# A change to a kernel

A Trainium2 kernel in raw Bass. Each change is traced through the code before it is run; then its result is given, and at the end why.

## The inputs

From the reference program:

~~~python
D_MODEL = 2048
BATCH = 1
SEQ = 256
DEPTH = 2
HEAD_DIM = 128
A_HEADS = 6
A_HALF = HEAD_DIM // 2
A_WIDTH = A_HEADS * HEAD_DIM
B_HEADS = 6
B_WIDTH = B_HEADS * HEAD_DIM
B_Q_RANK = 512
B_KV_RANK = 256
IDX_HEADS = 16
IDX_DIM = 64
TOPK_MAX = 256
C_GROUPS = 4
C_GROUP_DIM = 128
C_WIDTH = C_GROUPS * C_GROUP_DIM
CHUNK = 128
MIX_WIDTH = A_WIDTH + B_WIDTH + C_WIDTH
IN_SIZES = (A_WIDTH, A_WIDTH, A_WIDTH, B_Q_RANK, B_KV_RANK, IDX_DIM, IDX_HEADS, C_WIDTH, C_WIDTH)
IN_COLS = sum(IN_SIZES)
MEM_LEN = 256
X_HEADS = 4
X_DIM = 128
FFN_HIDDEN = ((-(-8 * D_MODEL // 3) + 255) // 256) * 256
REL_BUCKETS = 32
REL_MAX_DIST = 128
REL_HEADS = A_HEADS + B_HEADS
Q_BLOCK = 128
EPS = 1e-6
DEPTH_2 = 1
HEAD_DIM_2 = 64
N_Q_HEADS = D_MODEL // 128
N_KV_HEADS = 4
Q_PER_KV = N_Q_HEADS // N_KV_HEADS
ATTN_W = N_Q_HEADS * HEAD_DIM_2
KV_W = N_KV_HEADS * HEAD_DIM_2
WINDOW = 128
BLOCK = 128
SSM_W = D_MODEL // 2
GROUP = 16
N_GROUPS = SSM_W // GROUP
STATE = 64
NORM_EPS = 1e-6
def setup_inputs(seed=0):
    out = dict(first_inputs(seed))
    for name, value in second_inputs(seed + 1).items():
        if name != "x":
            out[name + "_2"] = value
    return out
def setup_inputs(seed=0):
    import zlib
    import numpy as np
    out = dict(_drawn_inputs(seed))
    spreads = {}
    factors = {'c_ln_g': 2.932,
     'c_ln_b': 6.368,
     'norm_w_2': 8.0,
     'q_norm_w_2': 8.0,
     'k_norm_w_2': 8.0,
     'sinks_2': 8.0,
     'A_re_2': 64.0,
     'A_im_2': 64.0,
     'log_dt_2': 64.0,
     'B_re_2': 64.0,
     'B_im_2': 64.0,
     'C_re_2': 64.0,
     'C_im_2': 64.0,
     'b_glu_2': 53.093}
    for name, (base, spread) in spreads.items():
        noise = np.random.default_rng([zlib.crc32(name.encode()), seed]).standard_normal(out[name].shape)
        drawn = base * np.exp(spread * noise) if base else spread * noise
        out[name] = __import__('jax').numpy.asarray(drawn.astype(out[name].dtype))
    for name, factor in factors.items():
        out[name] = (out[name] * factor).astype(out[name].dtype)
    return out
~~~

## The kernel

This version passes the check below. Parts that the changes do not touch are left out, as marked.

~~~python
import math
from contextlib import ExitStack
import concourse.bass as bass
import numpy as np
from concourse import mybir
F32 = mybir.dt.float32
F32R = mybir.dt.float32r
ALU = mybir.AluOpType
ACT = mybir.ActivationFunctionType
AX = mybir.AxisListType
P = 128
D = 2048
KD = D // P
T = 256
NT = T // P
L = 2
# ... lines 17 to 19 left out
FF = 5632
# ... lines 21 to 23 left out
KU = 2
W = 512
SLOTS = 4
# ... lines 27 to 30 left out
        self.name, self.kchunks, self.width, self.form = name, kchunks, width, form
        self.unit, self.index = unit, index
        self.ku = KU * W // width if name in PACKED else KU
        self.units = kchunks // self.ku
        self.parity, self.turn = index % 2, index // 2
        self.end = unit + self.units
        self.blocks = width // P
def plan(specs):
    groups, unit = {}, 0
    for n, (name, kchunks, width, form) in enumerate(specs):
        groups[name] = Group(name, kchunks, width, form, unit, n)
# ... lines 42 to 44 left out
NJ = FF // W
START = [(f"mem_{a}{l}", KD, W, form) for l in range(L) for a, form in (("k", "C"), ("v", "T"))]
MG, MU = plan(START)
LAYER = [("cq", KD, W, "T"), ("ckv", KD, 336, "T"), ("qk0", KD, W, "C"), ("qi0", 4, W, "C"), ("uv1", 2, 256, "T"),
# ... lines 49 to 59 left out
LG, LU = plan(LAYER)
LN = len(LAYER)
NARROW = {g.unit + n: g.width for g in LG.values() if g.name not in PACKED and g.width < W for n in range(g.units)}
SECOND = [("q0", KD, W, "T"), ("q1", KD, W, "T"), ("kv", KD, W, "T"), ("u0", KD, W, "C"), ("u1", KD, W, "C")]
# ... lines 64 to 73 left out
SG, SU = plan(SECOND)
# ... lines 75 to 79 left out
    units = [("unit", g, n) for g in groups for n in range(g.units)]
# ... lines 81 to 87 left out
MIX_ORDER = (2, 0, 1, 3)
# ... lines 89 to 100 left out
    for tag, at, pitch, late in (("b", ends["uk1"] + 2, 2.7, (1, 2, 3, 4)),
                                 ("a", ends["va1"] - 2.4, 2, (1, 1.35, 2.35, 3.35))):
# ... lines 103 to 135 left out
LTP = numbered(LTURNS)
NTP = len(LTP)
NCT = 8
# ... lines 139 to 176 left out
STP = numbered(STURNS + ([] if len(STURNS) % 2 == 0 else ["end"]))
# ... lines 178 to 185 left out
class Pos:
    def __init__(self, layer, turn=None):
        self.layer, self.turn = layer, turn
    def n(self, kind, count):
        per, step, before = COUNTS[kind] if isinstance(kind, str) else (kind, 0, 0)
        if self.layer is None:
            return count
        value = self.layer * per + (before + count)
        return value if self.turn is None or not step else self.turn * step + value
# ... lines 195 to 205 left out
SC, _at = {}, 0
for _name, _n in [("norm_w", KD), ("mem_g", L * KD), ("q_w", 1), ("k_w", 1), ("b_glu", KD), ("skip", NCT),
                  ("A_re", 32), ("A_im", 32), ("log_dt", 32), ("halves", 2)]:
    SC[_name] = slice(_at, _at + _n)
    _at += _n
NSC = _at
TOEP = 384
NQ = 16
def build(nc, stream, x, mem, params, rows, post_g, sparams, sinks, onehot, rel, b_rows, c_pack, out,
          toep_scratch, mem_scratch, turn_scratch, map_scratch, b_scratch, u_scratch):
    ctx = ExitStack()
    with ctx:
        place = [nc.sbuf_base + (-nc.sbuf_base) % 512]
        base = place[0]
        ctx.enter_context(nc.sbuf_tensor("arena", [P, (nc.sbuf_usable_end - base) // 4 - 16], F32))
# ... lines 221 to 228 left out
        hi = [sb(f"hi{s}", [P, KU, W], F32R) for s in range(SLOTS)]
        lo = [sb(f"lo{s}", [P, KU, W], F32R) for s in range(SLOTS)]
        h = sb("h", [P, NT, D])
        x_at = place[0]
        xh = sb("xh", [P, KD, T], F32R)
        xl = sb("xl", [P, KD, T], F32R)
# ... lines 235 to 248 left out
        spar = sb("spar", [P, NSC])
# ... lines 250 to 266 left out
        cq = sb("cq", [P, NT, W])
# ... lines 268 to 347 left out
        acc = [ctx.enter_context(nc.psum_tensor(f"acc{n}", [P, NT, W], F32)) for n in range(2)]
        tp = [ctx.enter_context(nc.psum_tensor(f"tp{n}", [P, 4, T], F32)) for n in range(2)]
        accC = [a[:, :, :].rearrange("p a (b t) -> p (a b) t", t=T) for a in acc]
        def sem(name):
            return ctx.enter_context(nc.semaphore(name))
        raw_loaded = [sem(f"raw_loaded{s}") for s in range(SLOTS)]
        hi_done = sem("hi_done")
        split_done = sem("split_done")
        unit_used = sem("unit_used")
        acc_read = [sem(f"acc_read{n}") for n in range(2)]
        tp_full = sem("tp_full")
        tp_read = [sem(f"tp_read{n}") for n in range(2)]
# ... lines 360 to 376 left out
        par_loaded = sem("par_loaded")
# ... lines 378 to 381 left out
        h_quads = sem("h_quads")
# ... lines 383 to 385 left out
        out_squares = sem("out_squares")
        first_tile = sem("first_tile")
        out_sums = sem("out_sums")
# ... lines 389 to 394 stand in the diff
        y_taken = sem("y_taken")
        first_squares = sem("first_squares")
        rs_spread = sem("rs_spread")
# ... lines 398 to 427 left out
        par2_loaded = sem("par2_loaded")
# ... lines 429 to 495 left out
        def part_of(slot, g, k):
            if g.name in PACKED:
                return flat(slot)[:, k * g.width:(k + 1) * g.width]
            return slot[:, k, 0:g.width]
        def width_of(pos, u):
            return NARROW.get(u, W) if pos.layer in range(L) else W
        def pcol(name, n=0):
            return par[:, PC[name].start + n:PC[name].start + n + 1]
# ... lines 504 to 506 left out
        def see_turn(eng, pos, turn):
            eng.wait_ge(tp_full, pos.n("turn", turn + 1))
            return tp[turn % 2]
# ... lines 510 to 545 left out
        def _(sp):
# ... lines 547 to 561 left out
        def _(pe):
            def product(pos, g, a_h, a_l, only=None, quad_ready=None, unit_ready=None, also_read=None):
                a = (accC if g.form == "C" else acc)[g.parity]
                for n in range(g.units) if only is None else (only,):
                    if n == 0:
                        pe.wait_ge(acc_read[g.parity], pos.n("acc", g.turn + 1))
                        if also_read is not None:
                            also_read()
                    if unit_ready is not None:
                        unit_ready(n)
                    if quad_ready is not None and n % 2 == 0:
                        quad_ready(n // 2)
                    s = (g.unit + n) % SLOTS
                    pe.wait_ge(split_done, pos.n("unit", g.unit + n + 1 + SLOTS))
                    for k in range(g.ku):
                        c = n * g.ku + k
                        first, final = c == 0, c == g.kchunks - 1
                        high, low = part_of(hi[s], g, k), part_of(lo[s], g, k)
                        if g.form == "T":
                            for t in range(NT):
                                o = a[:, t, 0:g.width]
                                ah, al = a_h[:, c, t * P:(t + 1) * P], a_l[:, c, t * P:(t + 1) * P]
                                nc.tensor.matmul(o, ah, high, start=first, stop=False)
                                nc.tensor.matmul(o, ah, low, start=False, stop=False)
                                last = nc.tensor.matmul(o, al, high, start=False, stop=final)
                        else:
                            for b in range(g.blocks):
                                o = a[:, b, :]
                                wh, wl = hi[s][:, k, b * P:(b + 1) * P], lo[s][:, k, b * P:(b + 1) * P]
                                nc.tensor.matmul(o, wh, a_h[:, c, :], start=first and b % 2 == 0, stop=False,
                                                 skip_group_check=True)
                                nc.tensor.matmul(o, wh, a_l[:, c, :], start=False, stop=False, skip_group_check=True)
                                last = nc.tensor.matmul(o, wl, a_h[:, c, :], start=False, stop=final,
                                                        skip_group_check=True)
                    last.then_inc(unit_used, 1)
            def last_product(pos, g, a_h, a_l, also_read=None):
                early = g.units - 2
# ... lines 599 to 601 left out
                for t in range(NT):
                    for n in range(early, g.units):
                        if n == 0 and t == 0:
                            pe.wait_ge(acc_read[g.parity], pos.n("acc", g.turn + 1))
# ... lines 606 to 608 left out
                        if t == 0:
                            pe.wait_ge(split_done, pos.n("unit", g.unit + n + 1 + SLOTS))
                        for k in range(KU):
                            c = n * KU + k
                            ah, al = a_h[:, c, t * P:(t + 1) * P], a_l[:, c, t * P:(t + 1) * P]
# ... lines 614 to 617 left out
                        if t == NT - 1:
                            last.then_inc(unit_used, 1)
                    if t == 0:
                        last.then_inc(first_tile, 1)
            def transposes(pos, turn, blocks, begins=True, ends=True):
# ... lines 623 to 625 left out
                if ends:
                    last.then_inc(tp_full, 1)
            def norm(pos, k, tag, turns):
# ... lines 629 to 641 left out
            def raw_norm(pos, k, tag, turns):
                def tile(o, q, t):
                    for c in range(4):
                        last = nc.tensor.transpose(o[:, c, t * P:(t + 1) * P],
                                                   h[:, t, (4 * q + c) * P:(4 * q + c + 1) * P], ident[:, :])
                    return last
                def quad(q):
                    o = take_turn(pe, pos, turns[f"{tag}{q}"])
                    for t in range(NT):
                        pe.wait_ge(h_quads, pos.n(24, 8 * k + 2 * q + t + 1))
# ... lines 652 to 672 stand in the diff
                    if n == 3:
                        last_product(pos, LG[f"{tag}{n}"], a_h, a_l, also_read=squared)
                    else:
                        product(pos, LG[f"{tag}{n}"], a_h, a_l, quad_ready=None if n else quad_ready,
                                also_read=squared)
            pe.sem_inc(unit_used, SLOTS)
            pe.wait_ge(const_ready, 1)
            pos = Pos(None)
            def mem_quad(q):
# ... lines 682 to 687 left out
                last.then_inc(tp_full, 1)
            def mem_ready(n):
# ... lines 690 to 692 left out
                if n == 2:
                    pe.wait_ge(start_loaded, 32)
                    pe.wait_ge(acc_read[1], 1)
# ... lines 696 to 703 left out
            for n in range(MG["mem_v0"].units):
                product(pos, MG["mem_v0"], xh, xl, only=n)
                if n == 4:
                    pe.wait_ge(mem_spread, 1)
                    for t in range(NT):
                        transposes(pos, MTP[f"rsb{t}"], [(0, 0, rs_wide[:, t, :])])
            for n in range(MG["mem_k1"].units):
                product(pos, MG["mem_k1"], xh, xl, only=n, quad_ready=lambda q: pe.wait_ge(mem_split, q + 1))
# ... lines 712 to 724 stand in the diff
                            product(pos, g, cqh, cql, only=n)
                        else:
                            product(pos, g, ckh, ckl, only=n)
# ... lines 728 to 738 left out
                    elif step == "ix":
# ... lines 740 to 749 left out
                        last.then_inc(tp_full, 1)
                    elif step == "bL":
# ... lines 752 to 761 left out
                        last.then_inc(tp_full, 1)
                    elif step == "aL":
# ... lines 764 to 774 left out
                        last.then_inc(tp_full, 1)
# ... lines 776 to 780 left out
                    elif step == "bV":
# ... lines 782 to 791 left out
                        last.then_inc(tp_full, 1)
                    elif step == "aV":
# ... lines 794 to 806 left out
                        last.then_inc(tp_full, 1)
# ... lines 808 to 813 left out
                    elif step == "c":
# ... lines 815 to 817 left out
                        for t in range(NT):
                            for g in range(4):
                                w = PC["c_w"].start + g * P
                                last = nc.tensor.matmul(o[:, g, t * P:(t + 1) * P], cv[:, t, g * P:(g + 1) * P],
# ... lines 822 to 828 stand in the diff
                for i in range(NT):
                    o = take_turn(pe, pos, LTP[f"xL{i}"])
                    for hd in range(HX):
# ... lines 832 to 835 left out
                    last.then_inc(tp_full, 1)
                values = acc[LG["xq"].parity]
                for i in range(NT):
# ... lines 839 to 847 left out
                    last.then_inc(tp_full, 1)
                for i in range(NT):
# ... lines 850 to 852 left out
                            for b in range(NT):
                                last = nc.tensor.matmul(values[:, i, hd * P:(hd + 1) * P], vm[:, b, hd * P:(hd + 1) * P],
                                                        xz[i][:, hd, b * P:(b + 1) * P], start=b == 0, stop=b == 1)
# ... lines 856 to 862 stand in the diff
                                                   for c in range(4) for t in range(NT)])
                def down(pos, j):
                    after_turn(pe, pos, LTP[f"h{j}"])
                    for n in range(4):
                        if n == 3 and j == NJ - 2:
                            across(pos, NJ - 1)
                        product(pos, LG[f"down{j}_{n}"], hTh, hTl)
                def hidden(pos, j):
                    product(pos, LG[f"gate{j}"], xh, xl)
# ... lines 872 to 878 stand in the diff
                        hidden(Pos(layer, turn), j)
                for j in (NJ - 2, NJ - 1):
                    hidden(pos, j)
                after_turn(pe, pos, LTP[f"h{NJ - 1}"])
                for n in range(3):
# ... lines 884 to 891 stand in the diff
                transposes(pos, STP[f"rsb{t}"], [(0, 0, rs_wide2[:, t, :])])
            product(pos, SG["kv"], xh, xl)
            for step, *at in SMIX:
                if step == "unit":
                    g, n = at
                    if g is SG["ap0"] and n == 0:
# ... lines 898 to 909 left out
                elif step == "wL":
# ... lines 911 to 920 left out
                    last.then_inc(tp_full, 1)
# ... lines 922 to 926 left out
                elif step == "wV":
# ... lines 928 to 937 left out
                    last.then_inc(tp_full, 1)
# ... lines 939 to 986 left out
            def before(self, pos, g, n, limit):
                while self.next < min(g.unit + n + 1 + self.LEAD, limit):
                    self.split(pos, self.next)
                    self.next += 1
# ... lines 991 to 993 left out
        def _(act):
            def split(pos, u):
                s = u % SLOTS
                act.wait_ge(raw_loaded[s], pos.n("raw", 16 * (u // SLOTS + 1)))
                act.wait_ge(unit_used, pos.n("unit", u + 1))
                w = width_of(pos, u)
                nc.scalar.activation(hi[s][:, :, 0:w], raw[s][:, :, 0:w], ACT.Copy).then_inc(hi_done, 1)
            units = Splitter(split)
            def copy_group(pos, g, out, func=ACT.Copy):
# ... lines 1003 to 1005 left out
                nc.scalar.activation(out, a, func).then_inc(acc_read[g.parity], 1)
            def scaled_group(pos, g, out, func=ACT.Copy):
# ... lines 1008 to 1011 left out
                last.then_inc(acc_read[g.parity], 1)
# ... lines 1013 to 1019 left out
            def across_high(pos, tag, turns, gain, g):
                for q in range(4):
                    if q >= 2:
                        units.before(pos, g, 2 * q - 4, g.end)
                    o = see_turn(act, pos, turns[f"{tag}{q}"])
                    for c in range(4):
                        last = nc.scalar.activation(xh[:, 4 * q + c, :], o[:, c, :], ACT.Copy, scale=gain(4 * q + c))
                    last.then_inc(x_hi, 1)
            def norm(pos, k, tag, turns, gain, src, g):
# ... lines 1029 to 1035 stand in the diff
                    for c in range(4):
                        last = nc.scalar.activation(xh[:, 4 * q + c, :], o[:, c, :], ACT.Copy, scale=gain(4 * q + c))
                        if c % 2:
                            last.then_inc(x_pair, 1)
                squares_in(pos, h, k)
            def squares_out(pos, branch, groups, added=False):
                for n, g in enumerate(groups):
                    a = acc[g.parity]
                    if n == 3:
                        units.before(pos, g, g.units + (not added) - units.LEAD, LU + SLOTS)
                        act.wait_ge(first_tile, pos.n(3, branch + 1))
# ... lines 1047 to 1054 left out
                    for t in range(NT):
# ... lines 1056 to 1063 left out
                        elif not added and n < 3 and t == 1:
                            hold(act, y_taken, pos.n(6, 3 * branch + n + 1), passed)
                        act.drain()
                        last = nc.scalar.activation(junk[:, 0:W], y[:, t, n * W:(n + 1) * W] if added else a[:, t, :],
                                                    ACT.Square, scale=D ** -0.5, accum_out=pss[:, t, n:n + 1])
                        if n == 3:
                            last.then_inc(out_squares, 1)
                        elif not added and t == 0:
# ... lines 1072 to 1078 stand in the diff
                for c in range(heads):
                    z = lg[k % 2][:, c, 0:S]
                    last = nc.scalar.activation(z, z, ACT.Exp, bias=nmx[k % 2][:, c:c + 1],
                                                accum_out=sm[k % 2][:, c:c + 1])
                last.then_inc(exp_ready, 1)
            act.dma_start(spar[:, :], sparams).then_inc(par2_loaded, 16)
# ... lines 1085 to 1089 left out
            act.wait_ge(par2_loaded, 16)
            mem_g = lambda l, c: spar[:, SC["mem_g"].start + l * KD + c:SC["mem_g"].start + l * KD + c + 1]
            for q in range(4):
                units.before(pos, MG["mem_k0"], (-3, -2, -1, 1)[q], MU)
                if q == 3:
                    act.wait_ge(toep_full, 1)
                    nc.scalar.activation(toep[:, :], acc[1][0:12, 0, 0:TOEP], ACT.Copy).then_inc(toep_copied, 1)
# ... lines 1097 to 1108 left out
            for q in range(4):
# ... lines 1110 to 1113 left out
                act.wait_ge(unit_used, g.unit + 2 * q + 2 + SLOTS)
# ... lines 1115 to 1117 left out
            def mem_values(l):
# ... lines 1119 to 1122 left out
                for t in range(NT):
                    last = nc.scalar.activation(memkv[:, l, 1, t * W:(t + 1) * W], a[:, t, :], ACT.Copy,
                                                scale=rs[:, t:t + 1])
                last.then_inc(acc_read[g.parity], 1)
            mem_values(0)
            units.before(pos, MG["mem_k1"], 1, MU)
            nc.scalar.activation(sw[:, 0, :], spar[:, SC["log_dt"]], ACT.Exp).then_inc(ssm_exp, 1)
# ... lines 1130 to 1140 left out
            for layer in range(L):
# ... lines 1142 to 1147 left out
                for step, *at in MIX:
# ... lines 1149 to 1195 left out
                    elif step == "ix":
# ... lines 1197 to 1202 left out
                        nc.scalar.activation(lg[n % 2][:, :, 0:P * (i + 1)], o[:, :, 0:P * (i + 1)], ACT.Relu,
                                             scale=float(64 ** -0.5)).then_inc(tp_read[LTP[f"ix{i}_{b}"] % 2], 1)
# ... lines 1205 to 1312 left out
                else:
                    act.dma_start(craw[:, :, :, :].rearrange("p m s w -> p (m s w)"), c_pack).then_inc(craw_loaded, 16)
                    for j in range(1, NJ):
# ... lines 1316 to 1321 left out
                        if makes:
                            if c == 0:
                                act.wait_ge(maps_made, 1)
                            for half in range(2):
                                units.before(pos, LG[f"gate{j}"], 2 * half, LU + SLOTS)
                                act.drain()
                                for b in range(2 * half, 2 * half + 2):
                                    n = 4 * c + b
                                    nc.scalar.activation(turn_a[:, b, :], iota[:, :], ACT.Copy, scale=ssm[:, 3, n:n + 1])
                                    last = nc.scalar.activation(turn_b[:, b, :], iota[:, :], ACT.Identity,
                                                                scale=ssm[:, 5, n:n + 1], bias=round_)
# ... lines 1333 to 1412 left out
            for step, *at in SMIX:
# ... lines 1414 to 1442 left out
                elif step == "head_turns":
                    for n in range(2):
                        o = see_turn(act, pos, STP[f"tq{n}"])
                        for m in range(2):
                            rows_ = slice(64 * m, 64 * m + 64)
                            last = nc.scalar.activation(QP[rows_, 4 * n:4 * n + 4, m, :], o[rows_, :, :], ACT.Copy,
                                                        scale=q_w[rows_, :])
# ... lines 1450 to 1491 left out
                elif step == "b_spread":
# ... lines 1493 to 1495 left out
                    for q in range(2):
                        at_ = SC["halves"].start + q
                        last = nc.scalar.activation(wide[:, :, 64 * q:64 * q + 64], b_part[:, :, :], ACT.Copy,
                                                    scale=spar[0:96, at_:at_ + 1])
# ... lines 1500 to 1524 left out
            for n in range(2):
# ... lines 1526 to 1533 left out
                last.then_inc(acc_read[g.parity], 1)
# ... lines 1535 to 1547 left out
        def _(dve):
            def split(pos, u):
                s = u % SLOTS
                dve.wait_ge(hi_done, pos.n("unit", u + 1))
                w = width_of(pos, u)
                nc.vector.tensor_tensor(lo[s][:, :, 0:w], raw[s][:, :, 0:w], hi[s][:, :, 0:w].bitcast(F32),
                                        ALU.subtract).then_inc(split_done, 1)
            units = Splitter(split)
            def norm(pos, k, tag, turns, gain, src, g, keep=None):
                for t in range(NT):
                    dve.wait_ge(in_roots, pos.n("norm", NT * k + t + 1))
# ... lines 1559 to 1561 left out
                for q in range(4):
                    if q >= 2:
                        units.before(pos, g, 2 * q - 4, g.end)
                    dve.wait_ge(x_hi, pos.n("hi", HIS.get(f"{tag}{q}", q) + 1))
                    o = tp[turns[f"{tag}{q}"] % 2]
                    if keep is not None:
                        nc.vector.tensor_copy(keep[:, 4 * q:4 * q + 4, :], o[:, :, :])
                    for c in range(4):
                        last = nc.vector.scalar_tensor_tensor(xl[:, 4 * q + c, :], o[:, c, :], gain(4 * q + c),
                                                              xh[:, 4 * q + c, :].bitcast(F32), ALU.mult, ALU.subtract)
# ... lines 1572 to 1578 stand in the diff
                    dve.drain()
                    nc.vector.tensor_scalar(psum_, psum_, EPS, None, ALU.add).then_inc(out_sums, 1)
                for n, g in enumerate(groups):
                    if n == 3:
                        if not add:
                            units.before(pos, g, g.units + 1 - units.LEAD, LU + SLOTS)
# ... lines 1585 to 1597 left out
                    if not add and n < 3:
                        nc.vector.tensor_tensor(part[:, 1, :], a[:, 1, :], row_gain, ALU.mult).then_inc(y_taken, 1)
                        dve.wait_ge(first_squares, pos.n(6, 3 * k + n + 1))
                        nc.vector.tensor_tensor(part[:, 0, :], a[:, 0, :], row_gain, ALU.mult)\
                          .then_inc(acc_read[g.parity], 1)
                    elif not add:
# ... lines 1604 to 1609 left out
                        nc.vector.tensor_tensor(part[:, 1, :], a[:, 1, :], row_gain, ALU.mult)\
                          .then_inc(acc_read[g.parity], 1)
                    elif n < 2:
                        nc.vector.tensor_tensor(part, part, a[:, :, :], ALU.add).then_inc(acc_read[g.parity], 1)
                        dve.wait_ge(out_squares, pos.n(15, 5 * k + n + 1))
                        nc.vector.tensor_tensor(part, part, gains(n), ALU.mult)
                    elif n == 2:
                        nc.vector.tensor_tensor(part[:, 0, :], part[:, 0, :], a[:, 0, :], ALU.add).then_inc(y_third, 1)
                        nc.vector.tensor_tensor(part[:, 1, :], part[:, 1, :], a[:, 1, :], ALU.add)\
                          .then_inc(acc_read[g.parity], 1)
                    else:
                        nc.vector.tensor_tensor(part[:, 0, :], part[:, 0, :], a[:, 0, :], ALU.add).then_inc(y_half, 1)
                        first_sums()
                        units.before(pos, g, g.units - units.LEAD, LU + SLOTS)
                        see_group(dve, pos, g)
                        nc.vector.tensor_tensor(part[:, 1, :], part[:, 1, :], a[:, 1, :], ALU.add).then_inc(y_half, 1)
# ... lines 1626 to 1633 stand in the diff
                for q in (0, 1):
                    cols = slice(q * W, (q + 1) * W)
                    nc.vector.scalar_tensor_tensor(h[:, t, cols], y[:, t, cols], prs[:, t:t + 1], h[:, t, cols],
# ... lines 1637 to 1652 stand in the diff
                            dve.wait_ge(x_pair, pos.n(24, 8 * k + 2 * q + c // 2 + 1))
                        last = nc.vector.scalar_tensor_tensor(xl[:, 4 * q + c, :], o[:, c, :], gain(4 * q + c),
                                                              xh[:, 4 * q + c, :].bitcast(F32), ALU.mult, ALU.subtract)
# ... lines 1656 to 1664 stand in the diff
                nc.vector.tensor_scalar(nmx[k % 2][:, 0:heads], mx[k % 2][:, 0:heads], -scale, None, ALU.mult)\
                  .then_inc(max_ready, 1)
            dve.sem_inc(split_done, SLOTS)
            for n in range(2):
                dve.sem_inc(acc_read[n], 1)
                dve.sem_inc(tp_read[n], 1)
            pos = Pos(None)
            dve.wait_ge(par2_loaded, 16)
            mem_g = lambda l, c: spar[:, SC["mem_g"].start + l * KD + c:SC["mem_g"].start + l * KD + c + 1]
            units.before(pos, MG["mem_k0"], -3, MU)
            for q in range(4):
# ... lines 1676 to 1684 left out
                nc.vector.tensor_copy(memT[:, 4 * q:4 * q + 4, :], o[:, :, :])\
                  .then_inc(tp_read[MTP[f"mem{q}"] % 2], 1)
# ... lines 1687 to 1689 left out
            def mem_keys(l):
                g = MG[f"mem_k{l}"]
                a = see_group(dve, pos, g)
                nc.vector.tensor_tensor(memkv[:, l, 0, :].rearrange("p (b t) -> p b t", t=T), a[:, :, :],
                                        rsb[:, :].unsqueeze(1).to_broadcast([P, 4, T]), ALU.mult)\
                  .then_inc(acc_read[g.parity], 1)
            for q in range(4):
# ... lines 1697 to 1702 left out
                if q == 2:
                    for t in range(NT):
                        o = see_turn(dve, pos, MTP[f"rsb{t}"])
                        nc.vector.tensor_copy(rsb[:, t * P:(t + 1) * P], o[:, 0, 0:P])\
                          .then_inc(tp_read[MTP[f"rsb{t}"] % 2], 1)
# ... lines 1708 to 1760 left out
            for layer in range(L):
# ... lines 1762 to 1773 left out
                for step, *at in MIX:
# ... lines 1775 to 1940 left out
                    elif step == "out" and at[0] == "cu":
                        a = see_group(dve, pos, LG["cu"])
                        nc.vector.tensor_tensor(lg[0][:, :, :], a[:, :, :], rsb[:, :].unsqueeze(1).to_broadcast([P, 4, T]),
                                                ALU.mult).then_inc(acc_read[LG["cu"].parity], 1)
# ... lines 1945 to 1961 left out
                dve.wait_ge(in_roots, pos.n("norm", 2 * NT))
# ... lines 1963 to 1993 left out
                x_rows(1, 1)
                for i in range(NT):
                    dve.wait_ge(x_hi, pos.n("hi", HIS[f"xV{i}"] + 1))
# ... lines 1997 to 2003 stand in the diff
                    o = tp[LTP[f"h{j}"] % 2]
                    high, low = (h2h, h2l) if j == NJ - 1 else (hTh, hTl)
                    nc.vector.tensor_tensor(low[:, :, :], o[:, :, :], high[:, :, :].bitcast(F32), ALU.subtract)\
                      .then_inc(tp_read[LTP[f"h{j}"] % 2], 1)
                def gate(pos, j):
                    g = LG[f"up{j}"]
                    units.ahead(pos, g)
                    if j == 0:
                        nc.vector.memset(y[:, :, :], 0.0)
                        dve.wait_ge(in_roots, pos.n("norm", 3 * NT))
# ... lines 2014 to 2018 left out
                    last.then_inc(acc_read[g.parity], 1)
                    dve.drain().then_inc(gated, 1)
                def down(pos, j):
                    for n in range(4):
# ... lines 2023 to 2032 left out
                        nc.vector.tensor_tensor(y[:, :, n * W:(n + 1) * W], y[:, :, n * W:(n + 1) * W], a[:, :, :],
                                                ALU.add).then_inc(acc_read[g.parity], 1)
# ... lines 2035 to 2047 left out
                else:
                    def make_maps(part):
                        gain = [ssm[:, 1 + m, :].unsqueeze(2).to_broadcast([P, 4 * NCT, 32]) for m in range(2)]
# ... lines 2051 to 2064 left out
                    for j in range(1, NJ):
# ... lines 2066 to 2087 left out
                        if j == NJ - 1:
                            units.before(pos, LG[f"up{j}"], 4, LU + SLOTS)
                            dve.wait_ge(b_high, 1)
                            nc.vector.tensor_tensor(b_half[1][:, :], b_raw[:, :], b_half[0][:, :].bitcast(F32), ALU.subtract)\
# ... lines 2092 to 2098 stand in the diff
                units.ahead(pos, SG[name], SU)
            dve.wait_ge(par2_loaded, 16)
            raw_norm(pos, 0, "norm", STP, lambda c: spar[:, SC["norm_w"].start + c:SC["norm_w"].start + c + 1], SG["q0"],
                     add=True)
            units.before(pos, SG["q0"], 7, SU)
            dve.wait_ge(in_roots, pos.n("norm", NT))
# ... lines 2105 to 2117 left out
            for t in range(NT):
                o = see_turn(dve, pos, STP[f"rsb{t}"])
                nc.vector.tensor_copy(rsb2[:, t * P:(t + 1) * P], o[:, 0, 0:P]).then_inc(tp_read[STP[f"rsb{t}"] % 2], 1)
            ahead("kv")
            after_group(dve, pos, SG["kv"])
            def by_rows(name, out):
                g = SG[name]
                a = see_group(dve, pos, g)
                return nc.vector.tensor_tensor(out, a[:, :, :], rsb2[:, :].unsqueeze(1).to_broadcast([P, 4, T]),
                                               ALU.mult).then_inc(acc_read[g.parity], 1)
# ... lines 2128 to 2330 left out
        def _(pool):
# ... lines 2332 to 2358 left out
            for layer in range(L):
# ... lines 2360 to 2368 left out
                def norm(k):
# ... lines 2370 to 2455 left out
def units_of(w, group):
    w = np.asarray(w)
    k, width = w.shape
# ... lines 2459 to 2464 left out
def layer_blocks(a, l):
# ... lines 2466 to 2478 left out
    xo = a["x_wo"][l].reshape(W, D)
    for n in range(4):
        rows = a["w_out"][l].reshape(4, D // 4, D)[list(MIX_ORDER)].reshape(D, D)
# ... lines 2482 to 2505 left out
    for names, width in ((["q0", "q1"], 1024), (["kv"], W), (["ag0", "ag1"], 1024), (["u0", "u1"], 1024),
                         (["z0", "z1"], 1024), ([f"ga{n}" for n in range(4)], D), ([f"gs{n}" for n in range(4)], D)):
# ... lines 2508 to 2518 left out
    cols = {"norm_w": columns(a["norm_w_2"]), "mem_g": columns(a["mem_g"]), "q_w": np.tile(a["q_norm_w_2"], 2)[:, None],
            "k_w": np.tile(a["k_norm_w_2"], 2)[:, None], "b_glu": columns(a["b_glu_2"]),
            "skip": columns(a["D_skip_2"]), "A_re": state(a["A_re_2"]), "A_im": state(a["A_im_2"]),
            "log_dt": state(np.repeat(a["log_dt_2"], 64)),
            "halves": np.tile(np.repeat(np.eye(2, dtype=np.float32), 16, axis=0), (4, 1))}
# ... lines 2524 to 2571 left out
~~~

## The check

Each version is built for the chip and then run in the instruction-level simulator with its race detector on. The run must end, and the outputs must be finite and agree with the reference within bounds. A version can fail by a data race, a semaphore race, a deadlock, NaN or inf, wrong values, a read of memory that it has not written, or a refusal by the build. The simulator fills memory that was never written with NaN and refuses most reads of bytes that still belong to an earlier tile.

## Change 1, to the kernel above

~~~diff
--- before.py
+++ after.py
@@ -389,6 +389,9 @@
         out_roots = sem("out_roots")
         x_hi = sem("x_hi")
         x_pair = sem("x_pair")
+        x_first = sem("x_first")
+        x_early = sem("x_early")
+        x_tile = sem("x_tile")
         x_half = sem("x_half")
         y_half = sem("y_half")
         y_third = sem("y_third")
@@ -652,21 +655,52 @@
                         last = tile(o, q, t)
                     last.then_inc(tp_full, 1)
                 both = [take_turn(pe, pos, turns[f"{tag}{q}"]) for q in (0, 1)]
-                for t in range(NT):
+                early = k != 1
+                def first_quad(q, t):
+                    pe.wait_ge(h_quads, pos.n(24, 8 * k + 2 * t + q + 1))
+                    last = tile(both[q], q, t)
+                    if t == NT - 1:
+                        last.then_inc(tp_full, 1)
+                    elif early:
+                        last.then_inc(x_first, 1)
+                for q in (0, 1):
+                    first_quad(q, 0)
+                if not early:
                     for q in (0, 1):
-                        pe.wait_ge(h_quads, pos.n(24, 8 * k + 2 * t + q + 1))
-                        last = tile(both[q], q, t)
-                        if t == NT - 1:
-                            last.then_inc(tp_full, 1)
+                        first_quad(q, 1)
                 def unit_ready(n):
                     q = n // 2
                     if n % 2 == 0:
                         pe.wait_ge(x_half, pos.n(12, 4 * k + q + 1))
                     else:
                         after_turn(pe, pos, turns[f"{tag}{q}"])
-                        if q < 2:
+                        if early and q in (1, 2):
+                            quad(q + 1)
+                        elif not early and q < 2:
                             quad(q + 2)
-                return unit_ready
+                def first_units(g):
+                    a = acc[g.parity]
+                    pe.wait_ge(acc_read[g.parity], pos.n("acc", g.turn + 1))
+                    for t, n in ((0, 0), (0, 1), (1, 0), (1, 1)):
+                        s = (g.unit + n) % SLOTS
+                        if t == 0:
+                            pe.wait_ge(x_tile, pos.n(8, 4 * (k // 2) + n + 1))
+                            pe.wait_ge(split_done, pos.n("unit", g.unit + n + 1 + SLOTS))
+                        else:
+                            unit_ready(n)
+                        for j in range(g.ku):
+                            c = n * g.ku + j
+                            high, low = part_of(hi[s], g, j), part_of(lo[s], g, j)
+                            ah, al = xh[:, c, t * P:(t + 1) * P], xl[:, c, t * P:(t + 1) * P]
+                            nc.tensor.matmul(a[:, t, 0:g.width], ah, high, start=c == 0, stop=False)
+                            nc.tensor.matmul(a[:, t, 0:g.width], ah, low, start=False, stop=False)
+                            last = nc.tensor.matmul(a[:, t, 0:g.width], al, high, start=False, stop=False)
+                        if t == NT - 1:
+                            last.then_inc(unit_used, 1)
+                        else:
+                            pe.wait_ge(x_tile, pos.n(8, 4 * (k // 2) + 2 * n + 2))
+                            first_quad(n, 1)
+                return unit_ready, first_units
             def branch_products(pos, k, tag, a_h, a_l, quad_ready=None):
                 for n in range(4):
                     squared = None if n < 2 else (lambda: pe.wait_ge(out_squares, pos.n(15, 5 * k + n - 1)))
@@ -712,13 +746,16 @@
             product(pos, MG["mem_v1"], xh, xl)
             for layer in range(L):
                 pos = Pos(layer)
-                ready = raw_norm(pos, 0, "pre", LTP)
+                ready, first_units = raw_norm(pos, 0, "pre", LTP)
+                first_units(LG["cq"])
                 for step, *at in MIX:
                     if step == "unit":
                         g, n = at
                         if g is LG["qi0"] and n == 0:
                             after_turn(pe, pos, LTP["bq"])
                             after_turn(pe, pos, LTP["bkv"])
+                        if g is LG["cq"] and n < 2:
+                            continue
                         if g.kchunks == KD:
                             product(pos, g, xh, xl, only=n, unit_ready=ready if g is LG["cq"] else None)
                         elif g.kchunks == 4:
@@ -822,7 +859,7 @@
                                                         par[:, w:w + P], start=True, stop=True)
                         last.then_inc(tp_full, 1)
                 branch_products(pos, 0, "wo", xh, xl, lambda q: pe.wait_ge(mix_split, pos.n(4, q + 1)))
-                ready = raw_norm(pos, 1, "xpre", LTP)
+                ready, _ = raw_norm(pos, 1, "xpre", LTP)
                 product(pos, LG["xq"], xh, xl, unit_ready=ready)
                 after_group(pe, pos, LG["xq"])
                 pe.wait_ge(memkv_loaded, pos.n(32, 32))
@@ -856,7 +893,8 @@
                     last.then_inc(x_values, 1)
                 pe.wait_ge(x_split, pos.n(2, 2))
                 branch_products(pos, 1, "xo", cqh, cql)
-                ready = raw_norm(pos, 2, "fpre", LTP)
+                ready, first_units = raw_norm(pos, 2, "fpre", LTP)
+                first_units(LG["gate0"])
                 def across(pos, j):
                     pe.wait_ge(gated, pos.n("gated", j + 1))
                     transposes(pos, LTP[f"h{j}"], [(c, t, hm[j % 2][:, t, c * P:(c + 1) * P])
@@ -872,7 +910,8 @@
                     across(pos, j - 1)
                     product(pos, LG[f"up{j}"], xh, xl)
                     down(pos, j - 1)
-                product(pos, LG["gate0"], xh, xl, unit_ready=ready)
+                for n in range(2, LG["gate0"].units):
+                    product(pos, LG["gate0"], xh, xl, only=n, unit_ready=ready)
                 product(pos, LG["up0"], xh, xl)
                 with pe.Fori(0, (NJ - 1) // 2 - 1) as turn:
                     for j in (1, 2):
@@ -884,8 +923,10 @@
                     product(pos, LG[f"down{NJ - 1}_{n}"], h2h, h2l)
                 last_product(pos, LG[f"down{NJ - 1}_3"], h2h, h2l)
             pos = Pos(L)
-            ready = raw_norm(pos, 0, "norm", STP)
-            product(pos, SG["q0"], xh, xl, unit_ready=ready)
+            ready, first_units = raw_norm(pos, 0, "norm", STP)
+            first_units(SG["q0"])
+            for n in range(2, SG["q0"].units):
+                product(pos, SG["q0"], xh, xl, only=n, unit_ready=ready)
             product(pos, SG["q1"], xh, xl)
             pe.wait_ge(rs_spread, pos.n(1, 1))
             for t in range(NT):
@@ -1029,7 +1070,25 @@
                 squares_in(pos, src, k)
                 across_high(pos, tag, turns, gain, g)
             def raw_norm(pos, k, tag, turns, gain, g):
-                for q in range(4):
+                early = k != 1
+                def first_tile_high(q, t):
+                    o = tp[turns[f"{tag}{q}"] % 2]
+                    rows = slice(t * P, (t + 1) * P)
+                    for c in range(4):
+                        last = nc.scalar.activation(xh[:, 4 * q + c, rows], o[:, c, rows], ACT.Copy, scale=gain(4 * q + c))
+                        if c % 2:
+                            last.then_inc(x_pair if t else x_early, 1)
+                if early:
+                    units.before(pos, g, -2, g.end)
+                    for q in (0, 1):
+                        act.wait_ge(x_first, pos.n(4, 2 * (k // 2) + q + 1))
+                        first_tile_high(q, 0)
+                    units.before(pos, g, -1, g.end)
+                    for q in (0, 1):
+                        see_turn(act, pos, turns[f"{tag}{q}"])
+                        first_tile_high(q, 1)
+                    units.before(pos, g, 1, g.end)
+                for q in range(2 if early else 0, 4):
                     if q:
                         units.before(pos, g, 2 * q - 2, g.end)
                     o = see_turn(act, pos, turns[f"{tag}{q}"])
@@ -1072,7 +1131,7 @@
                             last.then_inc(first_squares, 1)
                     if n < 3:
                         last.then_inc(out_squares, 1)
-                units.before(pos, groups[3], groups[3].units, LU + SLOTS)
+                units.before(pos, groups[3], groups[3].units - (2 if branch else 0), LU + SLOTS)
             def exps(pos, n, k, heads):
                 S = P * (PAIRS[k][0] + 1)
                 act.wait_ge(max_ready, n)
@@ -1572,7 +1631,7 @@
                     last.then_inc(tp_read[turns[f"{tag}{q}"] % 2], 1)
             def gains(n):
                 return gpost[:, n * W:(n + 1) * W].unsqueeze(1).to_broadcast([P, NT, W])
-            def branch_out(pos, k, groups, add=False):
+            def branch_out(pos, k, groups, add=False, then=None):
                 def first_sums():
                     dve.wait_ge(out_squares, pos.n(15, 5 * k + 3))
                     nc.vector.tensor_reduce(psum_, pss[:, :, 0:3], AX.X, ALU.add)
@@ -1626,8 +1685,9 @@
                         dve.drain().then_inc(acc_read[g.parity], 1)
                         dve.wait_ge(out_roots, pos.n(6, 2 * k + 1))
                         add_tile(0)
-                        late = y[:, :, 2 * W:3 * W]
-                        nc.vector.tensor_tensor(late, late, gains(2), ALU.mult)
+                if k:
+                    units.before(pos, groups[3], groups[3].units - 2, LU + SLOTS)
+                    then()
                 dve.drain()
                 dve.wait_ge(out_roots, pos.n(6, 2 * k + 2))
             def add_tile(t):
@@ -1637,16 +1697,43 @@
                                                    ALU.mult, ALU.add).then_inc(h_quads, 1)
             def add_quad(q, add=False):
                 cols = slice(q * W, (q + 1) * W)
-                if q == 3 and add:
+                if add:
                     nc.vector.tensor_tensor(y[:, :, cols], y[:, :, cols], gains(q), ALU.mult)
                     dve.drain()
                 for t in range(NT):
                     nc.vector.scalar_tensor_tensor(h[:, t, cols], y[:, t, cols], prs[:, t:t + 1], h[:, t, cols],
                                                    ALU.mult, ALU.add).then_inc(h_quads, 1)
+            def first_tile_low(pos, k, tag, turns, gain, q, t):
+                o = tp[turns[f"{tag}{q}"] % 2]
+                rows = slice(t * P, (t + 1) * P)
+                for c in range(4):
+                    if c % 2 == 0 and t == 0:
+                        dve.wait_ge(x_early, pos.n(8, 4 * (k // 2) + 2 * q + c // 2 + 1))
+                    elif c % 2 == 0:
+                        dve.wait_ge(x_pair, pos.n(24, 8 * k + 2 * q + c // 2 + 1))
+                    last = nc.vector.scalar_tensor_tensor(xl[:, 4 * q + c, rows], o[:, c, rows], gain(4 * q + c),
+                                                          xh[:, 4 * q + c, rows].bitcast(F32), ALU.mult, ALU.subtract)
+                    if c % 2 and t == 0:
+                        last.then_inc(x_tile, 1)
+                    elif c == 1:
+                        last.then_inc(x_half, 1)
+                if t == NT - 1:
+                    last.then_inc(tp_read[turns[f"{tag}{q}"] % 2], 1)
             def raw_norm(pos, k, tag, turns, gain, g, sums=True, add=False):
                 if sums:
                     add_tile(1)
-                for q in range(4):
+                elif k != 1:
+                    units.before(pos, g, -2, g.end)
+                    first_tile_low(pos, k, tag, turns, gain, 0, 0)
+                if k != 1:
+                    first_tile_low(pos, k, tag, turns, gain, 1, 0)
+                    for q in (0, 1):
+                        first_tile_low(pos, k, tag, turns, gain, q, 1)
+                    units.before(pos, g, -1, g.end)
+                    if sums:
+                        add_quad(2, add)
+                    units.before(pos, g, 1, g.end)
+                for q in range(0 if k == 1 else 2, 4):
                     o = tp[turns[f"{tag}{q}"] % 2]
                     for c in range(4):
                         if c % 2 == 0:
@@ -1656,9 +1743,13 @@
                         if c == 1:
                             last.then_inc(x_half, 1)
                     last.then_inc(tp_read[turns[f"{tag}{q}"] % 2], 1)
-                    if sums and q < 2:
+                    if k != 1 and q == 2:
+                        units.before(pos, g, 2, g.end)
+                        if sums:
+                            add_quad(3, add)
+                    if k == 1 and q < 2:
                         add_quad(q + 2, add)
-                    units.before(pos, g, 2 * q, g.end)
+                    units.before(pos, g, 2 * q - (k != 1), g.end)
             def maxima(k, src, heads, S, scale):
                 nc.vector.tensor_reduce(mx[k % 2][:, 0:heads], src, AX.X, ALU.max)
                 dve.drain()
@@ -1997,7 +2088,8 @@
                     nc.vector.tensor_tensor(cql[:, :, i * P:(i + 1) * P],
                                             acc[LG["xq"].parity][:, i, :].rearrange("p (a b) -> p a b", b=P),
                                             cqh[:, :, i * P:(i + 1) * P].bitcast(F32), ALU.subtract).then_inc(x_split, 1)
-                branch_out(pos, 1, [LG[f"xo{n}"] for n in range(4)])
+                branch_out(pos, 1, [LG[f"xo{n}"] for n in range(4)],
+                           then=lambda: first_tile_low(pos, 2, "fpre", LTP, lambda c: pcol("f_pre_g", c), 0, 0))
                 raw_norm(pos, 2, "fpre", LTP, lambda c: pcol("f_pre_g", c), LG["gate0"])
                 def across(pos, j):
                     dve.wait_ge(x_hi, pos.n("hi", HIS[f"h{j}"] + 1))
@@ -2092,7 +2184,15 @@
                               .then_inc(b_low, 1)
                         gate(pos, j)
                         down(pos, j - 1)
-                branch_out(pos, 2, [LG[f"down{NJ - 1}_{n}"] for n in range(4)], add=True)
+                def next_tile_low():
+                    if layer + 1 < L:
+                        dve.wait_ge(par_loaded, Pos(layer + 1).n(32, 32))
+                        first_tile_low(Pos(layer + 1), 0, "pre", LTP, lambda c: pcol("mix_pre_g", c), 0, 0)
+                    else:
+                        dve.wait_ge(par2_loaded, 16)
+                        first_tile_low(Pos(L), 0, "norm", STP,
+                                       lambda c: spar[:, SC["norm_w"].start + c:SC["norm_w"].start + c + 1], 0, 0)
+                branch_out(pos, 2, [LG[f"down{NJ - 1}_{n}"] for n in range(4)], add=True, then=next_tile_low)
                 units.new_layer()
             pos = Pos(L)
             def ahead(name):
~~~

### Trace

1. Hunks in diff order.
 - Semaphores `x_first`, `x_early` and `x_tile` are new.
 - PE `raw_norm`: for k = 0 and 2 the two first quads go tile by tile, `quad(2)`/`quad(3)` come one quad later, and `first_units(g)` multiplies units 0 and 1. It touches `tp`, `acc[g.parity]`, `xh`, `xl`, `h_quads`, `unit_used`.
 - PE callers: `cq`, `gate0` and `q0` run `first_units` and then units 2 onward; `xq` drops the second result.
 - ACT `raw_norm`: `first_tile_high` on half tiles. `squares_out` splits two units fewer for branches 1 and 2.
 - DVE `branch_out`: `then()` is added and the `late` product leaves. `add_quad` applies `gains(q)` for q = 2 also. `first_tile_low` is new and `raw_norm` is reordered.
 - DVE callers pass `then` for `fpre` and for the next layer or `norm`.

2. Counts of the new semaphores.
 - `x_first`: q = 0, 1 at t = 0 gives two per early norm and four per layer. The wait `pos.n(4, 2 * (k // 2) + q + 1)` asks 1, 2 for k=0 and 3, 4 for k=2, then 5, 6 in layer 1, and 9, 10 at `Pos(L)`.
 - `x_early`: c = 1 and 3 for two quads gives four per norm, eight per layer. DVE asks 1, 2 (q=0) and 3, 4 (q=1).
 - `x_tile`: four per norm, eight per layer. PE asks n+1 (1, 2) before the unit and 2n+2 (2, 4) before the next transposes.
 
 Each is incremented by one engine, in its program order. All agree.

3. Counts of the old semaphores.
 - `x_pair` was 8 per norm. Now t=1 of q=0, 1 gives four and the loop from q=2 gives four.
 - `x_half` was 4 per norm. In `first_tile_low`, t=0 always takes the `x_tile` arm, and t=1 with c=1 takes `elif c == 1`. That is one per quad, four in all.
 - `tp_full` is incremented at `t == NT - 1` only, `tp_read` likewise.
 - `h_quads` waits keep 8k+2t+q+1 for the first two quads, and DVE still adds in the order `add_tile(0)`, `add_tile(1)`, quad 2, quad 3.
 
 Nothing drifts.

4. Can PE write `tp` while another engine reads the same bank? `tp` is [P,4,256] fp32, so c = 0, 1 lie in one 2 KiB bank and c = 2, 3 in the next. The Trainium skill (PSUM page) makes any two engines on one bank and quadrant an error, even at other columns. `first_quad(n, 1)` writes banks that still hold tile 0. It follows `pe.wait_ge(x_tile, pos.n(8, 4 * (k // 2) + 2 * n + 2))`, DVE's last read of that quad's tile 0; DVE itself waited for ACT's `x_early`. ACT against DVE: DVE reads pair 0 only after ACT's c=1, and ACT is then in the other bank. Closed for both tiles.

5. Do the first matmuls have their operands? Trip (0,0): chunks 0, 1 with `x_tile` at least 1, posted by DVE's c=1 op. Trip (0,1): chunks 2, 3 with `x_tile` at least 2. Trip (1,0): `x_half` 4k+1 covers chunks 0, 1 of tile 1. Trip (1,1): `after_turn` of quad 0 covers chunks 2, 3. Unit 2 reads both tiles of chunks 4, 5: `x_half` 4k+2 comes from quad 1's tile 1, after quad 1's tile 0 on the same DVE queue. Closed.

6. Accumulation: `start=c == 0` falls once per t. `a[:, t, 0:512]` is exactly one bank, so tile 1's start cannot clear tile 0's bits. The interleaved transposes write `tp`, other banks. `product(..., only=n)` from 2 has `first` false and closes the group at the last chunk. `unit_used` rises once per unit, at t=1. The `acc_read` wait moves into `first_units`. `cq` and `q0` are form T; `gate0`'s entry is left out, but `hm[j % 2][:, t, ...]` holds tokens in partitions, as T gives.

7. Is `units.LEAD` large enough? Its line is left out. If it were 2, `before(g, -2)` would split only unit 0; DVE would split unit 1 after `first_tile_low(1, 1)`, which needs `first_quad(1, 1)`, which follows PE's wait for unit 1: a deadlock. The start code has `units.before(pos, MG["mem_k0"], -3, MU)`, which does something only for LEAD of 3 or more. With 4, the old `before(groups[3].units)` would split unit end+4, needing unit `end` used before its own inputs existed. So LEAD = 3.

8. Splits with LEAD 3. `before(-2)` gives units 0, 1, what trips (0,0) and (0,1) need. Unit 1 reuses the slot of unit -3, already used. ACT `before(-1)` splits unit 2, whose slot was freed by the previous product. `before(1)` splits 3 and 4; 4 needs unit 0 used, which needs `x_half` from DVE, which needs ACT's tile 1, already issued. `before(2)` splits 5 and needs unit 1 used: `tp_read` of quad 0, done. No cycle yet.

9. Middle and last. PE unit 3 runs `quad(2)`, waiting for `h_quads` 8k+5 and 8k+6. DVE reaches `add_quad(2)` after splitting unit 2 alone, so unit 2 can run. DVE then splits 3, 4 and waits for `x_pair` 8k+5; ACT has split 5 and sees quad 2. DVE frees that turn, splits 5, runs `add_quad(3)`, then splits 6, which ACT splits once unit 2 is used. ACT `before(4)` splits 7 once unit 3 is used; unit 3's low half came in `before(1)`. PE unit 5 runs `quad(3)` after quad 2's `tp_read`. DVE ends with `before(5)`, cut at `g.end`, with unit 7's high half done by ACT. No cycle.

10. `then()` blocks DVE before `add_tile(1)`. It needs `x_early`, so ACT, so `x_first`, so PE's tile-0 transposes. These need only `h_quads` 8k+1, 8k+2 and the earlier products. For add, `add_tile(0)` and the `acc_read` release stand before `then()`. For xo, the place of `add_tile(0)` is in lines left out, but PE's order on `h_quads` demands it before `add_tile(1)`. ACT ends `squares_out` at unit end+1, needing only units through end-3 used. Closed.

11. Removed `late`: does quad 2 get its gain exactly once? `add_quad` with `add` multiplies `y[:, :, cols]` for q = 2 and 3, with a drain before use; q < 2 still gets it in `branch_out`. `add` already had to be true after the add branch for q = 3. For k=1 and k=2 it is false and the gain was applied earlier. Once each.

12. Parameters in `next_tile_low`: it waits `par_loaded` for `Pos(layer + 1)`, or `par2_loaded`. The issuer of the parameter DMA is left out; only `dve.drain()` and the `out_roots` wait stood between in shown code. Layer 0 with `sums=False` runs `first_tile_low` 0,0 through the `elif`. Overwriting `xh`: ACT waits `x_first`, after all earlier matmuls, which the Trainium skill (TensorE page) says complete in order.

13. Forecast: every count, bank and split closes. The riskiest access is `first_quad(n, 1)` into banks just read, closed by the `x_tile` 2n+2 wait. The remaining risk lies in the left-out parameter load and the lines around `squares_out`. A pass is expected.

Verdict before the run: it passes the check (chance of passing: 85 in 100).

### Result

The version passed the check. It also gave the right result on a Trainium2 chip.

## Why change 1 passed

A near version deadlocked:

~~~text
DeadlockException: Deadlock detected!
simulate(): machine quiescent with 32 timeline(s) still parked — deadlock:
  core 0 I-1096: parked on SemWait { wait: SyncWait { sync_type: semaphore, id: 105, ant_name: Some("split_done"), wait_mode: sem_ge_imm, wait_value: Some(44), wait_reg: None }, receive_overhead_ns: 29 }
  core 0 I-14438: parked on SemWait { wait: SyncWait { sync_type: semaphore, id: 135, ant_name: Some("lam_ready"), wait_mode: sem_ge_imm, wait_value: Some(1), wait_reg: None }, receive_overhead_ns: 8 }
[cut]
~~~

From that version to this one:

~~~diff
--- before.py
+++ after.py
@@ -1091,5 +1091,5 @@
                 for q in range(2 if early else 0, 4):
                     if q:
-                        units.before(pos, g, 2 * q - 2 - early, g.end)
+                        units.before(pos, g, 2 * q - 2, g.end)
                     o = see_turn(act, pos, turns[f"{tag}{q}"])
                     for c in range(4):
~~~

The place that broke in the near version is the ACT splitting in `raw_norm`. `before` stops at `g.unit + n + 1 + self.LEAD`, and ACT's last call there must reach the group's eighth unit, unit 7. The value of `LEAD` is left out; the calls point to 3. The kept line `units.before(pos, g, 2 * q - 2, g.end)` gives `before(4)` at q = 3. Its bound is unit 8, so units 6 and 7 are split before ACT waits for quad 3. Unit 7 needs only unit 3 used, and DVE has already split unit 3.

The near version subtracts `early`, so its last call is `before(3)`, whose bound is unit 7. ACT leaves the norm with unit 7 unsplit. The message fits: `split_done` parked at 44 is 32 start units, plus SLOTS 4, plus unit 7 of `cq` and one. The 32 is four start groups of eight, taken as the offset that `COUNTS` holds.

The waiter is likely PE in `product`. DVE's `before(5)` would then wait on `hi_done` for the same unit. What ACT waits for next is left out. The deciding rule is the `Splitter` bound, from the code, confirmed by the message. The same line stood in the passing kernel.

The trace in hindsight. The forecast was right. Steps 8 and 9 decided it: ACT's `before(2)` and `before(4)`, and "with unit 7's high half done by ACT", which is exactly the half the near version lacks. Step 12's "left out" issuer is that of `par_loaded` alone: `act.dma_start(spar[:, :], sparams).then_inc(par2_loaded, 16)` is printed.

Step 7 inferred LEAD = 3 from two calls, assuming that the `mem_k0` call has an effect; the near run's missing unit 7 agrees, since a lead of 4 would have split it in `before(3)`. The form of `gate0` in step 6, and the issuer behind `par_loaded` and the place of `add_tile(0)` in steps 12 and 10, rested on left-out lines. The pass settles these for the simulated schedule; the chip run separately gave the right result.

To carry over. When a norm loop that also splits weight units ahead is re-staged, compute the last unit each engine's final `before` call reaches, and check that it covers every unit of the group that another engine needs before it can meet that engine's next wait.
